# A change to a kernel

A Trainium2 kernel in Tile. Each change is traced through the code before it is run; then its result is given, and at the end why.

## The inputs

From the reference program:

~~~python
D_MODEL = 1024
BATCH = 1
SEQ = 256
DEPTH = 2
N_MIXERS = 2
N_LAYERS_A = (DEPTH + 1) // 2
N_LAYERS_B = DEPTH // 2
EPS = 1e-6
N_MOD = 6
MLA_HEADS = 16
Q_LORA = 512
KV_LORA = 256
QK_NOPE = 64
QK_ROPE = 32
V_HEAD = 64
ROPE_THETA = 10000.0
Q_BLOCK = 128
MASK_VALUE = -1e30
GDN_HEADS = 8
GDN_DK = 128
GDN_DV = 128
CONV_K = 4
CHUNK = 64
D_FF = 2816
N_EXPERTS = 8
TOP_K = 2
D_FF_EXPERT = 1408
MLA_IN = Q_LORA + KV_LORA + QK_ROPE
GDN_QKV = 2 * GDN_HEADS * GDN_DK + GDN_HEADS * GDN_DV
GDN_IN = GDN_QKV + GDN_HEADS * GDN_DV + 2 * GDN_HEADS
kernel_name = 'hybrid_mla_gdn_moe_adaln'
_drawn_inputs = setup_inputs
def setup_inputs(seed: int = 0) -> dict:
    key = jax.random.key(seed)
    ks = iter(jax.random.split(key, 40))
    f32 = jnp.float32
    def nrm(shape, fan_in, scale=1.0):
        return jax.random.normal(next(ks), shape, f32) * (scale * fan_in ** -0.5)
    def gain(shape):
        return 1.0 + 0.05 * jax.random.normal(next(ks), shape, f32)
    D = D_MODEL
    A, Bn = N_LAYERS_A, N_LAYERS_B
    x = jax.random.normal(next(ks), (BATCH, SEQ, D), f32)
    c = jax.random.normal(next(ks), (BATCH, D), f32)
    positions = jnp.broadcast_to(jnp.arange(SEQ, dtype=jnp.int32)[None, :], (BATCH, SEQ))
    dt = jnp.exp(jax.random.uniform(next(ks), (Bn, GDN_HEADS), f32,
                                    minval=jnp.log(0.001), maxval=jnp.log(0.1)))
    return {
        'x': x,
        'c': c,
        'positions': positions,
        'ada_w': nrm((DEPTH, D, N_MOD * D), D, 0.5),
        'ada_b': 0.02 * jax.random.normal(next(ks), (DEPTH, N_MOD * D), f32),
        'norm_mix': gain((DEPTH, D)),
        'norm_ffn': gain((DEPTH, D)),
        'mla_w_in': nrm((A, D, MLA_IN), D),
        'mla_q_norm': gain((A, Q_LORA)),
        'mla_w_qb': nrm((A, Q_LORA, MLA_HEADS * (QK_NOPE + QK_ROPE)), Q_LORA),
        'mla_kv_norm': gain((A, KV_LORA)),
        'mla_w_kvb': nrm((A, KV_LORA, MLA_HEADS * (QK_NOPE + V_HEAD)), KV_LORA),
        'mla_w_out': nrm((A, MLA_HEADS * V_HEAD, D), MLA_HEADS * V_HEAD),
        'ffn_w_gate_up': nrm((A, D, 2 * D_FF), D),
        'ffn_w_down': nrm((A, D_FF, D), D_FF),
        'gdn_w_in': nrm((Bn, D, GDN_IN), D),
        'gdn_conv_w': nrm((Bn, CONV_K, GDN_QKV), CONV_K),
        'gdn_a_log': jnp.log(jax.random.uniform(next(ks), (Bn, GDN_HEADS), f32,
                                                minval=1.0, maxval=16.0)),
        'gdn_dt_bias': dt + jnp.log(-jnp.expm1(-dt)),
        'gdn_out_norm': gain((Bn, GDN_DV)),
        'gdn_w_out': nrm((Bn, GDN_HEADS * GDN_DV, D), GDN_HEADS * GDN_DV),
        'moe_w_router': nrm((Bn, D, N_EXPERTS), D),
        'moe_w_gate_up': nrm((Bn, N_EXPERTS, D, 2 * D_FF_EXPERT), D),
        'moe_w_down': nrm((Bn, N_EXPERTS, D_FF_EXPERT, D), D_FF_EXPERT),
        'final_norm': gain((D,)),
    }
def setup_inputs(seed=0):
    import zlib
    import numpy as np
    out = dict(_drawn_inputs(seed))
    spreads = {}
    factors = {'mla_q_norm': 8.0,
     'mla_kv_norm': 4.982,
     'gdn_a_log': 3.283,
     'gdn_out_norm': 12.73,
     'norm_ffn': 3.283}
    for name, (base, spread) in spreads.items():
        noise = np.random.default_rng([zlib.crc32(name.encode()), seed]).standard_normal(out[name].shape)
        drawn = base * np.exp(spread * noise) if base else spread * noise
        out[name] = __import__('jax').numpy.asarray(drawn.astype(out[name].dtype))
    for name, factor in factors.items():
        out[name] = (out[name] * factor).astype(out[name].dtype)
    return out
~~~

## The kernel

This version passes the check below. Parts that the changes do not touch are left out, as marked.

~~~python
from contextlib import ExitStack
import concourse.bass as bass
import concourse.tile as tile
from concourse import mybir
from concourse._compat import with_exitstack
F32 = mybir.dt.float32
F32R = mybir.dt.float32r
BF16 = mybir.dt.bfloat16
I32 = mybir.dt.int32
AF = mybir.ActivationFunctionType
OP = mybir.AluOpType
AX = mybir.AxisListType
D = 1024
S = 256
ND = 8
# ... lines 16 to 19 left out
AHEAD = 6
# ... lines 21 to 36 left out
def hybrid_kernel(ctx: ExitStack, tc: tile.TileContext, rope_rows, x, c, positions, ada_w, ada_b,
# ... lines 38 to 42 left out
    cst = ctx.enter_context(tc.tile_pool(name="cst", bufs=1))
    wrw = ctx.enter_context(tc.tile_pool(name="wrw", bufs=10))
    hx = ctx.enter_context(tc.tile_pool(name="hx", bufs=1))
# ... lines 46 to 48 left out
    adp = ada_stack.enter_context(tc.tile_pool(name="adp", bufs=2, side="right"))
    phases = []
    banks = {}
    def phase(name, nmm=4):
# ... lines 53 to 55 left out
        banks["pool"] = phases[-1].enter_context(
            tc.tile_pool(name=name + "_ps", bufs=1, space=bass.MemoryType.PSUM, reuse_waits="tile"))
        banks["mm"], banks["acc"] = nmm, 8 - nmm
        return phases[-1].enter_context(tc.tile_pool(name=name, bufs=2, reuse_waits="tile"))
    sm = phase("sm_mla", 3)
    def bigt(shape, dt=F32, name="big", tag=None, bufs=1):
        return sm.tile(shape, dt, name=name, tag=tag or name, bufs=bufs)
    def mm_bank(name="mm"):
        return banks["pool"].tile([128, 512], F32, name=name, tag="mm", bufs=banks["mm"])
    def acc_bank(name="acc"):
        return banks["pool"].tile([128, 512], F32, name=name, tag="acc", bufs=banks["acc"])
    mm = nc.tensor.matmul
# ... lines 68 to 71 left out
    ident = cst.tile([128, 128], F32)
# ... lines 73 to 81 left out
    col_of = {}
# ... lines 83 to 89 left out
        col_of[name] = r0
# ... lines 91 to 100 left out
    cols = cst.tile([128, 39], F32)
    adab = cst.tile([128, 2, 6, 8], F32)
    convw = cst.tile([128, 4, 24], F32)
    csil = cst.tile([128, 8], F32)
    pt = acc_bank("pt")
    nc.tensor.transpose(pt[:, 0:8], crow, ident[:8, :8])
    nc.scalar.activation(csil, pt[:, 0:8], AF.Silu)
    pt = acc_bank("pt")
    nc.tensor.transpose(pt[:, 0:39], rows, ident[:39, :39])
    nc.vector.tensor_copy(cols, pt[:, 0:39])
    pt = acc_bank("pt")
    nc.tensor.transpose(pt[:, 0:96], arow, ident[:96, :96])
    nc.vector.tensor_copy(adab.rearrange("p l m k -> p (l m k)"), pt[:, 0:96])
    nc.tensor.transpose(pt[:, 128:224], vrow, ident[:96, :96])
    nc.vector.tensor_copy(convw.rearrange("p i k -> p (i k)"), pt[:, 128:224])
    def col(name, i):
        return cols[:, col_of[name] + i:col_of[name] + i + 1]
    def wload(srcs, shape, name="w", ring=None):
        raw = (ring or wrw).tile(shape, F32, name=name, tag="w")
        for dst, src in srcs(raw):
            nc.sync.dma_start(dst, src)
        return raw
    nsplit = [0]
    pool_share = [0]
    def half_tiles(shape):
        pool = wsp
        if more_halves:
            more_halves.append(0)
            if len(more_halves) % 6 in (2, 3):
                pool = more_halves[0]
        return pool.tile(shape, F32R, name="whi", tag="hi"), pool.tile(shape, F32R, name="wlo", tag="lo")
    def wsplit(raw, shape, views=None):
        hi, lo = half_tiles(shape)
        nsplit[0] += 1
        eng = nc.gpsimd if pool_share[0] and nsplit[0] % pool_share[0] == 0 else nc.vector
        for rv, dv in views or [(lambda t: t, lambda t: t)]:
            nc.scalar.copy(dv(hi), rv(raw))
            eng.tensor_tensor(dv(lo), rv(raw), dv(hi).bitcast(F32), op=OP.subtract)
        return hi, lo
    def kcols(w, c0, n):
        return w.rearrange("(k p) c -> p k c", p=128)[:, :, c0:c0 + n]
    def wtile(w, c0, n, kpt=4, views=None):
        res = []
        for k0 in range(0, w.shape[0] // 128, kpt):
            raw = wload(lambda t: [(t, kcols(w, c0, n)[:, k0:k0 + kpt])], [128, kpt, n])
            hi, lo = wsplit(raw, [128, kpt, n], views)
            res += [(hi[:, k], lo[:, k]) for k in range(kpt)]
        return res
    def mmw(ps, wk, b, rhi, rlo, first=True, last=True, m=128):
        for k, (h, l) in enumerate(wk):
            mm3(ps, h[:, b:b + m], l[:, b:b + m], rhi[:, k, :], rlo[:, k, :],
                first and k == 0, last and k == len(wk) - 1)
    def mmw2(ps, wk, rhi, rlo):
        n = len(wk)
        for k, (h, l) in enumerate(wk):
            for b in range(2):
                o, c = ps[:, b * S:(b + 1) * S], slice(b * 128, (b + 1) * 128)
                mm(o, lhsT=h[:, c], rhs=rhi[:, k, :], start=k == 0 and b == 0, stop=False, skip_group_check=True)
                mm(o, lhsT=h[:, c], rhs=rlo[:, k, :], start=False, stop=False, skip_group_check=True)
                mm(o, lhsT=l[:, c], rhs=rhi[:, k, :], start=False, stop=k == n - 1, skip_group_check=True)
    def mm3(ps, lhi, llo, rhi, rlo, first, last):
        mm(ps, lhsT=lhi, rhs=rhi, start=first, stop=False)
# ... lines 163 to 189 stand in the diff
        steps = [(v, k) for v in vectors for k in range(8)]
        raws = {}
        def load(i):
            if i < len(steps):
                (layer, m), k = steps[i]
                raws[i] = adp.tile([128, D], F32, name="adaw", tag="w")
                wv = ada_w[layer].rearrange("(k p) c -> p k c", p=128)
                (nc.sync).dma_start(raws[i], wv[:, k, m * D:(m + 1) * D])
        load(0)
        for i, (v, k) in enumerate(steps):
            load(i + 1)
            raw = raws.pop(i)
            if k == 0:
                acc = ada_acc()
            s = csil[:, k:k + 1].to_broadcast([128, D])
            if i % 2 or 24 <= i < 64:
                nc.scalar.activation(raw if k else acc, raw, AF.Copy, scale=csil[:, k:k + 1])
            else:
                nc.gpsimd.tensor_tensor(raw if k else acc, raw, s, op=OP.mult)
            if k:
                nc.gpsimd.tensor_tensor(acc, acc, raw, op=OP.add)
# ... lines 211 to 216 left out
    def pump(n=1):
        for _ in range(n):
            next(pool_ada, None)
            pumped[0] += 1
    def finish_ada(lag=2, bank=None):
        for v in [v for v in done if pumped[0] >= done[v][1] + lag]:
            yield from ada_fin(*v, done.pop(v)[0], bank or mm_bank)
    def ada_dve(layer, m, acc):
        wv = ada_w[layer].rearrange("(k p) c -> p k c", p=128)
        for k in range(8):
            raw = sm.tile([128, D], F32, name="adaw", tag="adaw", bufs=2)
            nc.sync.dma_start(raw, wv[:, k, m * D:(m + 1) * D])
            if k:
                nc.vector.scalar_tensor_tensor(acc, in0=raw, scalar=csil[:, k:k + 1], in1=acc,
                                               op0=OP.mult, op1=OP.add)
            else:
                nc.vector.tensor_scalar(acc, raw, csil[:, 0:1], None, op0=OP.mult)
            yield
    def ada_fin(layer, m, acc, bank=mm_bank):
        ps = bank("ada")
        for j in range(4):
            mm(ps[32 * j:32 * j + 32, :S], lhsT=ones32, rhs=acc[:, j * S:(j + 1) * S], start=True, stop=True,
               tile_position=(0, 32 * j))
        row = adp.tile([128, S], F32, name="adarow", tag="row", bufs=1)
        nc.vector.tensor_copy(row, ps[:, :S])
        yield
        pt = bank("adat")
        for cc in range(2):
            nc.tensor.transpose(pt[:, cc * 128:(cc + 1) * 128], row[:, cc * 128:(cc + 1) * 128], ident)
        nc.vector.tensor_tensor(
            modT[layer, m].rearrange("p (j c) -> p j c", c=2),
            pt[:, :S].rearrange("p (c j r) -> p j c r", c=2, j=4)[:, :, :, 0],
            adab[:, layer, m].rearrange("p (j c) -> p j c", c=2), op=OP.add)
    scl = {(l, w): cst.tile([128, 8], F32, name=f"scl{l}{w}") for l in range(2) for w in range(2)}
    def ada_scale(layer, which):
        name = "nm" if which == 0 else "nf"
        m = 1 if which == 0 else 4
        g = cols[:, col_of[name] + 8 * layer:col_of[name] + 8 * layer + 8]
        nc.vector.scalar_tensor_tensor(scl[layer, which][:, :], in0=modT[layer, m][:, :], scalar=1.0,
                                       in1=g, op0=OP.add, op1=OP.mult)
    def rsqrt(r, x, n):
# ... lines 258 to 261 left out
        for _ in range(3):
# ... lines 263 to 265 left out
    def rsqrt_pool(r, x, t):
        ri = r.bitcast(I32)
        nc.gpsimd.tensor_scalar(ri, x.bitcast(I32), -0.5, float(0x5f3759df), op0=OP.mult, op1=OP.add)
        for _ in range(3):
# ... lines 270 to 273 left out
    def square_x(d):
        q = sm.tile([128, S], F32, name="sq", tag="sq", bufs=4)
        nc.scalar.activation(q, xT[:, d, :], AF.Square)
        return q
    class Squares:
        def __init__(self, n, bank):
            self.n, self.i, self.ps = n, 0, bank("ss")
        def add(self, q):
            for t in range(2):
                mm(self.ps[:, t:t + 1], lhsT=q[:, t * 128:(t + 1) * 128], rhs=ones32[:, 0:1],
                   start=self.i == 0 and t == 0, stop=self.i == self.n - 1, skip_group_check=True)
            self.i += 1
        def add_x(self, d):
            self.add(square_x(d))
        def rstd(self, n):
            xe = cst.tile([128, 2], F32, name="xe2", tag="xe2", bufs=2)
            r = cst.tile([128, 2], F32, name="r2", tag="r2", bufs=2)
            nc.vector.tensor_scalar(xe, self.ps[:, 0:2], 1.0 / n, EPS, op0=OP.mult, op1=OP.add)
            rsqrt(r, xe, 2)
            return r
# ... lines 294 to 317 stand in the diff
            p = mm_bank("dump")
            for t in range(2):
                nc.tensor.transpose(p[:, t * 128:(t + 1) * 128], xT[:, i, t * 128:(t + 1) * 128], ident)
            o = sm.tile([128, S], F32, name="dumpo", tag="sq", bufs=4)
            nc.vector.tensor_copy(o, p[:, :S])
            nc.sync.dma_start(out.rearrange("o (t p) d -> p (o t) d", p=128)[:, :, i * 128:(i + 1) * 128],
                              o.rearrange("p (t f) -> p t f", t=2))
    class Flow:
        def __init__(self, slabs, uses, on_pool, live):
            self.slabs, self.uses, self.on_pool, self.live = slabs, uses, on_pool, live
# ... lines 328 to 333 stand in the diff
            while self.loads < min(upto + 1, len(self.slabs)):
                src, shape, _ = self.slabs[self.loads]
                self.raw[self.loads] = wload(src if callable(src) else lambda t: [(t, src)], shape)
                self.loads += 1
        def split(self, now):
            i = self.splits
            self.load(i)
            _, shape, views = self.slabs[i]
            raw = self.raw.pop(i)
            hi, lo = half_tiles(shape)
            eng = nc.gpsimd if self.on_pool(i) else nc.vector
            vs = views or [(lambda t: t, lambda t: t)]
            for rv, dv in vs:
                nc.scalar.copy(dv(hi), rv(raw))
            def sub():
                if self.low.pop(i, None):
                    for rv, dv in vs:
                        eng.tensor_tensor(dv(lo), rv(raw), dv(hi).bitcast(F32), op=OP.subtract)
            self.low[i] = sub
            if now:
                sub()
            else:
                self.later(1, sub)
            self.slab[i] = [(hi[:, k], lo[:, k]) for k in range(shape[1])]
            self.splits += 1
        def tick(self):
            self.slot += 1
            for fn in self.due.pop(self.slot, ()):
                fn()
        def begin(self):
            self.u += 1
            self.tick()
            for i in self.uses[self.u]:
                while self.splits <= i:
                    self.split(True)
# ... lines 369 to 378 stand in the diff
                got = next(g, "end")
                if got == "end":
                    self.sides.remove(g)
                elif got != "free":
                    live += 1
                if live == self.live:
                    break
        def idle(self):
            self.tick()
            self.advance()
        def drain(self):
            while self.sides or self.due:
                self.idle()
    OUT_USES = [(t,) for t in range(4) for _ in range(2)] + [(4 + t,) for t in range(4)] * 2
    def out_slabs(w):
        return [(kcols(w, t * 256, 256)[:, k0:k0 + 4], [128, 4, 256], None) for k0 in (0, 4) for t in range(4)]
    def out_proj(flow, s0, hi, lo, gate, ready, before_last, blocks):
        bank = [mm_bank("res") for _ in range(3)]
        def rows(j, t, ks):
            while not all(k in ready for k in ks):
                flow.idle()
            flow.begin()
            for k in ks:
                h, l = flow.slab[s0 + j][k % 4]
                for b in range(2):
                    o, c = bank[t][:, b * S:(b + 1) * S], slice(b * 128, (b + 1) * 128)
                    mm(o, lhsT=h[:, c], rhs=hi[:, k, :], start=k == 0 and b == 0, stop=False, skip_group_check=True)
                    mm(o, lhsT=h[:, c], rhs=lo[:, k, :], start=False, stop=False, skip_group_check=True)
                    mm(o, lhsT=l[:, c], rhs=hi[:, k, :], start=False, stop=k == 7, skip_group_check=True)
            flow.advance()
        for t in range(4):
            if t == 3:
                bank.append(acc_bank("res"))
# ... lines 412 to 420 left out
        for t in range(4):
            rows(4 + t, t, (6, 7))
            for b in range(2):
                d = 2 * t + b
                nc.vector.scalar_tensor_tensor(xT[:, d, :], in0=bank[t][:, b * S:(b + 1) * S],
                                               scalar=gate[:, d:d + 1], in1=xT[:, d, :], op0=OP.mult, op1=OP.add)
# ... lines 427 to 431 left out
    ang = sm.tile([128, S], F32, name="ang", tag="nt")
    nn = sm.tile([128, S], F32, name="nn", tag="nt")
# ... lines 434 to 437 left out
    for sft in (20, 10, 0):
        nc.vector.tensor_scalar(nn, ang, 1.0 / (2 * math.pi * 2 ** sft), MAGIC, op0=OP.mult, op1=OP.add)
        nc.vector.tensor_scalar(nn, nn, MAGIC, None, op0=OP.subtract)
# ... lines 441 to 445 left out
    nc.gpsimd.affine_select(out=upper, in_=upper, pattern=[[1, 128]], base=-1, channel_multiplier=-1,
                            compare_op=OP.is_ge, fill=0.0)
    halfpi = cst.tile([128, 1], F32)
    nc.vector.memset(halfpi, math.pi / 2)
    cosT = sm.tile([128, S], F32, name="cosT", bufs=1)
    sinT = sm.tile([128, S], F32, name="sinT", bufs=1)
# ... lines 452 to 459 stand in the diff
        for b in range(2):
            for t in range(2):
                nc.tensor.transpose(p[:, b * S + t * 128:b * S + (t + 1) * 128],
                                    xtok[:, t, (d + b) * 128:(d + b + 1) * 128], ident)
# ... lines 464 to 470 stand in the diff
    lat_l = bigt([128, 6, S], F32R, "lat_l")
    KT = [bigt([128, 8, S], name=f"KT{i}") for i in range(2)]
    QT = [bigt([128, 8, S], name=f"QT{i}") for i in range(2)]
    V = bigt([128, 2, D], name="V")
    identb = sm.tile([128, 128], BF16, name="identb", bufs=1)
    nc.vector.tensor_copy(identb, ident)
    maskb = sm.tile([128, 128], BF16, name="maskb", bufs=1)
    nc.gpsimd.memset(maskb, 0.0)
    nc.gpsimd.affine_select(out=maskb, in_=maskb, pattern=[[-1, 128]], base=0, channel_multiplier=1,
                            compare_op=OP.is_ge, fill=-1e30)
    VIEW_KV = [(lambda a, s=s: a.rearrange("p k (h e) -> p k h e", e=128)[:, :, :, s * 64:s * 64 + 64],
                lambda a, s=s: a.rearrange("p k (s h e) -> p k s h e", s=2, e=64)[:, :, s]) for s in range(2)]
# ... lines 483 to 493 stand in the diff
        t, i = int(name[1]), len(slabs)
        at[name] = i
        if name[0] == "k":
            slabs.append((kcols(w_kvb, t * 512, 512), [128, 2, 512], VIEW_KV))
            uses += [(i,)] * 2
        else:
            slabs += [(kcols(w_qb, t * 384, 384)[:, k0:k0 + 2], [128, 2, 384], VIEW_Q) for k0 in (0, 2)]
            uses += [(i, i + 1)] * 3
# ... lines 502 to 510 stand in the diff
    q3 = slice(96, 128)
    kr = sm.tile([128, S], F32, name="kr", bufs=1)
    def latent(i, gname, j, ps):
# ... lines 514 to 522 stand in the diff
            ks = sm.tile([128, S], F32, name="ks", tag="nt", bufs=2)
            nc.vector.stream_shuffle(ks[q3, :], kr[q3, :], swap)
            nc.vector.tensor_tensor(kr[q3, :], kr[q3, :], cosT[q3, :], op=OP.mult)
            nc.vector.tensor_tensor(ks[q3, :], ks[q3, :], sinT[q3, :], op=OP.mult)
            nc.vector.tensor_tensor(kr[q3, :], kr[q3, :], ks[q3, :], op=OP.add)
        flow.later(1, turn)
        flow.later(2, lambda: nc.scalar.copy(KT[0][64:96, :, :], kr[q3, None, :].to_broadcast([32, 8, S])))
        flow.later(6, lambda: nc.scalar.copy(KT[1][64:96, :, :], kr[q3, None, :].to_broadcast([32, 8, S])))
    def latent_rms(name, first, nblk, n):
        sq = Squares(nblk, acc_bank)
        for i in range(first, first + nblk):
            sq.add(lsq[i])
        yield
        rt = sq.rstd(n)
        yield
        yield
        rb = in_rows(rt, acc_bank)
        r = sm.tile([128, S], F32, name=name, bufs=1)
        nc.scalar.copy(r, rb)
        rms[name] = r, rt
    heads, ready = {}, set()
    scale = (NOPE + ROPE) ** -0.5
    OTh = hx.tile([128, 8, S], F32R, name="OTh", tag="hhi")
    OTl = hx.tile([128, 8, S], F32R, name="OTl", tag="hlo")
    def attend(hp):
        scs, Ps, PTs, sts = [], [], [], []
        for s in range(2):
            h = 2 * hp + s
            Q, K = QT[h // 8][0:96, h % 8, :], KT[h // 8][0:96, h % 8, :]
            ps = acc_bank("sc")
            scs.append(ps)
            mm(ps[:, 0:128], lhsT=Q[:, 0:128], rhs=K[:, 0:128], start=True, stop=True, skip_group_check=True)
            mm(ps[:, 128:384], lhsT=Q[:, 128:256], rhs=K, start=False, stop=True, skip_group_check=True)
            mm(ps.rearrange("p (a b) -> p a b", b=128)[:, 0:3:2, :], lhsT=identb,
               rhs=maskb[:, None, :].to_broadcast([128, 2, 128]), start=False, stop=True, skip_group_check=True)
        for s in range(2):
            ps = scs[s]
            st = sm.tile([128, 6], F32, name="st", tag="st", bufs=6)
            sts.append(st)
# ... lines 562 to 565 left out
        for s in range(2):
            P = sm.tile([128, 384], F32, name="P", tag="P", bufs=5)
            Ps.append(P)
            for u, c in enumerate((slice(0, 128), slice(128, 384))):
                nc.scalar.activation(P[:, c], scs[s][:, c], AF.Exp, bias=sts[s][:, 2 + u:3 + u], scale=scale,
# ... lines 571 to 574 left out
        for s in range(2):
            for u, c in enumerate((slice(0, 128), slice(128, 384))):
                nc.vector.tensor_scalar(Ps[s][:, c], Ps[s][:, c], sts[s][:, u:u + 1], None, op0=OP.mult)
        yield
        for s in range(2):
            pt = acc_bank("pT")
            for i in range(3):
                nc.tensor.transpose(pt[:, i * 128:(i + 1) * 128], Ps[s][:, i * 128:(i + 1) * 128], ident)
            PT = sm.tile([128, 384], F32, name="PT", tag="PT", bufs=3)
            nc.scalar.copy(PT, pt[:, 0:384])
            PTs.append(PT)
        yield
        po = acc_bank("po")
        for u, (r, c) in enumerate(((slice(0, 256), slice(0, 256)), (slice(256, 384), slice(128, 256)))):
            for s in range(2):
                h = 2 * hp + s
                mm(po[64 * s:64 * s + 64, c], lhsT=V[:, u, h * 64:(h + 1) * 64], rhs=PTs[s][:, r],
                   start=u == 0, stop=True, tile_position=(0, 64 * s), skip_group_check=True)
        nc.scalar.copy(OTh[:, hp, :], po[:, :S])
        yield
        nc.vector.tensor_tensor(OTl[:, hp, :], po[:, :S], OTh[:, hp, :].bitcast(F32), op=OP.subtract)
        ready.add(hp)
    def keys(t, ps):
        for hp in range(2):
            for s in range(2):
                h = 4 * t + 2 * hp + s
                nc.vector.tensor_tensor(KT[h // 8][0:64, h % 8, :], ps[64 * s:64 * s + 64, hp * S:(hp + 1) * S],
                                        rms["rkv"][0][64 * s:64 * s + 64, :], op=OP.mult)
    def values(t, ps):
        for tb in range(2):
            nc.scalar.activation(V[:, tb, t * 256:(t + 1) * 256], ps[:, tb * S:(tb + 1) * S], AF.Copy,
                                 scale=rms["rkv"][1][:, tb:tb + 1])
    def rotary_queries(t, ps):
        qr = sm.tile([128, S], F32, name="qr", tag="nt", bufs=2)
        qs = sm.tile([128, S], F32, name="qs", tag="sq", bufs=4)
        nc.vector.tensor_tensor(qr, ps[:, :S], rms["rq"][0], op=OP.mult)
        nc.vector.stream_shuffle(qs, qr, swap)
        nc.vector.tensor_tensor(qr, qr, cosT, op=OP.mult)
        nc.vector.tensor_tensor(qs, qs, sinT, op=OP.mult)
        nc.vector.tensor_tensor(qr, qr, qs, op=OP.add)
        def put():
            for j in range(4):
                h = 4 * t + j
                nc.scalar.copy(QT[h // 8][64:96, h % 8, :], qr[32 * j:32 * j + 32, :])
            flow.sides.extend([attend(2 * t), attend(2 * t + 1)])
        flow.later(3, put)
    def queries(t, hp, ps):
        for s in range(2):
# ... lines 623 to 660 stand in the diff
                    for k in range(2):
                        vh, vl = wk[k][0][:, 256:512], wk[k][1][:, 256:512]
                        mm(o, lhsT=kvh[:, k, c], rhs=vh, start=k == 0, stop=False)
# ... lines 664 to 683 stand in the diff
    def before_ffn():
        while done or pumped[0] < 24:
            pump()
            list(finish_ada(0, acc_bank))
        ada_scale(0, 1)
        sqm.append(Squares(ND, acc_bank))
# ... lines 690 to 697 left out
    for i, _ in enumerate(mla()):
        if i > 1 and i % 5 < 3 and pumped[0] < 24:
            pump()
        if fin is None and done:
            fin = finish_ada(4, acc_bank)
# ... lines 703 to 705 left out
    sqx = sqm[0]
    if stop == 1:
        return dump()
    phases.pop().close()
    gc_stack = ctx.enter_context(ExitStack())
    gc = gc_stack.enter_context(tc.tile_pool(name="gc", bufs=1, reuse_waits="tile"))
    sm = phase("sm_ffn")
# ... lines 713 to 734 left out
    for q in range(4):
        r = slice(32 * q + 8, 32 * q + 16)
# ... lines 737 to 741 left out
        pt = mm_bank("pt")
# ... lines 743 to 746 left out
        same = {}
# ... lines 748 to 763 left out
    slabs, gu_at, down_at = [], {}, {}
# ... lines 765 to 771 left out
    uses = [(i,) for i in range(len(slabs))]
    flow = Flow(slabs, uses, lambda i: i < 2, 3)
# ... lines 774 to 776 left out
    hhi, hlo = norm(0, 1, sqx, mm_bank)
# ... lines 778 to 807 left out
    def ffn():
        rest = ada_rest()
        for f in range(NF):
            ps = mm_bank("gu")
            for g in range(2):
                flow.begin()
                for k in range(4):
                    h, l = flow.slab[gu_at[f] + g][k]
                    rh, rl = hhi[:, 4 * g + k, :], hlo[:, 4 * g + k, :]
                    for b in range(2):
                        o, c = ps[:, b * S:(b + 1) * S], slice(b * 128, (b + 1) * 128)
                        mm(o, lhsT=h[:, c], rhs=rh, start=k == 0 and g == 0 and b == 0, stop=False,
                           skip_group_check=True)
# ... lines 821 to 855 left out
    for i, _ in enumerate(ffn()):
# ... lines 857 to 864 left out
    sqx = sqm[0]
    if stop == 2:
        return dump()
    sm = phase("sm_gdn", 3)
    hhi, hlo = norm(1, 0, sqx, acc_bank)
# ... lines 870 to 875 left out
        return sm.tile([128, S], F32, name=name, tag="sq", bufs=4)
# ... lines 877 to 880 left out
        nc.scalar.activation(ge, ba, AF.Abs, bias=dta[:, 0:1])
        yield
        pt = acc_bank("bt")
# ... lines 884 to 912 left out
        pt = acc_bank("Lt")
# ... lines 914 to 926 left out
    def bmm(lhs, rhs):
        ps = acc_bank("inv")
        for i in range(4):
            for r, at in halves:
                mm(ps[r, i * 64:(i + 1) * 64], lhsT=lhs[r, i, :], rhs=rhs[r, i, :], start=True, stop=True,
                   tile_position=at)
# ... lines 933 to 935 left out
    def chain(hp):
        qk = qks[hp]
        while decay_gen[0] in flow.sides:
# ... lines 939 to 945 left out
        for s in range(2):
            sq = sm.tile([128, 2, S], F32, name="sqq", tag="W")
# ... lines 948 to 1055 left out
        W = sm.tile([128, 2, 2, 128], F32, name="Wv", tag="Wv")
        sS = sm.tile([128, 2, 128], F32, name="sS", tag="sS", bufs=1)
        lo, hi_ = slice(0, 64), slice(64, 128)
# ... lines 1059 to 1085 left out
        ps = acc_bank("o")
# ... lines 1087 to 1112 left out
        while hp not in zts:
            yield "free"
        pt = acc_bank("ot")
# ... lines 1116 to 1119 left out
        nc.vector.scalar_tensor_tensor(og, in0=pt.rearrange("p (s c) -> p s c", s=2), scalar=col("on", 0),
                                       in1=zts[hp], op0=OP.mult, op1=OP.mult)
# ... lines 1122 to 1131 left out
    slabs, uses = [], []
# ... lines 1133 to 1143 left out
    flow = Flow(slabs, uses, lambda i: i < 3 or i % 8 == 1, LIVE)
    def conv(dst, ps, i, done):
        cv = sm.tile([128, S], F32, name="cv", tag="cv", bufs=2)
        nc.scalar.activation(cv, ps[:, :S], AF.Copy, scale=convw[:, 3, i:i + 1])
        def taps():
            for j in range(3):
                sh = 3 - j
# ... lines 1151 to 1170 left out
    def main():
        n = 0
        for kind, p in PROJ:
# ... lines 1174 to 1178 left out
            for b in range(2):
                ps = mm_bank("pj")
                for g in range(2):
                    flow.begin()
                    mmw(ps[:, :S], flow.slab[n + g], b * 128, hhi[:, 4 * g:], hlo[:, 4 * g:], first=g == 0,
                        last=g == 1)
# ... lines 1185 to 1197 left out
    def before_moe():
# ... lines 1199 to 1201 left out
        pb = acc_bank("wrb")
# ... lines 1203 to 1213 left out
    def tokens(t):
        if t < 4:
            raw = gu_load(0, 2 * t, 0, 256)
            hi, lo = half_tiles([128, 2, 2, 256])
# ... lines 1218 to 1234 left out
        pt = acc_bank("xt")
# ... lines 1236 to 1245 left out
            q = sm.tile([128, S], F32, name="sq", tag="sq", bufs=4)
# ... lines 1247 to 1257 left out
    for i, _ in enumerate(main()):
# ... lines 1259 to 1276 left out
    ss = rt("ss", (128, 2))
    rx = rt("rx", (128, 2))
    nc.vector.reduce_sum(ss, ssq, axis=AX.X)
# ... lines 1280 to 1287 left out
    nc.vector.tensor_tensor(rxl, rx, rxh.bitcast(F32), op=OP.subtract)
# ... lines 1289 to 1309 left out
    ps = acc_bank("pos")
# ... lines 1311 to 1320 left out
    more_halves.append(ctx.enter_context(tc.tile_pool(name="wsp2", bufs=2, reuse_waits="tile")))
    sm = phase("sm_moe", 5)
    pool_share[0] = 0
    cmb2 = sm.tile([128, 2, NE, 2], F32R, name="cmb2", bufs=1)
    slot = sm.tile([128, 128], F32, name="slot", bufs=1)
    nc.gpsimd.iota(slot, pattern=[[1, 128]], base=0, channel_multiplier=0, allow_small_or_imprecise_dtypes=True)
    identr = sm.tile([128, 128], F32R, name="identr", bufs=1)
    nc.scalar.copy(identr, ident)
    for k0 in (0, 2):
        raw = gu_load(0, k0, 256, 256)
        hi, lo = half_tiles([128, 2, 2, 256])
        nc.scalar.copy(hi, raw)
        nc.gpsimd.tensor_tensor(lo, raw, hi.bitcast(F32), op=OP.subtract)
        pre.append((hi, lo))
    def routed():
        pt = acc_bank("tot")
# ... lines 1337 to 1347 left out
        nc.vector.tensor_tensor(comb, comb, w2.to_broadcast([128, 2, NE]), op=OP.mult)
        nc.vector.tensor_tensor(oh0, oh0, w1.to_broadcast([128, 2, NE]), op=OP.mult)
# ... lines 1350 to 1353 left out
    def experts(base, between):
# ... lines 1355 to 1360 left out
        def place(p, eng):
# ... lines 1362 to 1378 left out
        def gather(p, share=False):
            XH = bigt([128, 8, S], F32R, "XH", bufs=2)
# ... lines 1381 to 1445 left out
        def expert(e, XH, XL, more):
            sl = slice((e % 2) * 128, (e % 2) * 128 + 128)
            for c0, n in GROUPS:
                ps = mm_bank("gu")
                for k0 in range(0, 8, 2):
                    hi, lo = pre.pop(0) if pre else wsplit(gu_load(e, k0, c0, n), [128, 2, 2, n])
                    for k in range(2):
                        h, l = (a[:, k].rearrange("p g c -> p (g c)") for a in (hi, lo))
                        kk = k0 + k
# ... lines 1455 to 1490 left out
    load = nc.values_load(mosti, min_val=0, max_val=S)
# ... lines 1492 to 1497 left out
    fn = bigt([128, D], F32, "fn", tag="XH", bufs=2)
    nc.sync.dma_start(fn, bass.AP(tensor=final_norm.tensor, offset=final_norm.offset, ap=[[0, 128], [1, D]]))
# ... lines 1500 to 1535 left out
def kernel(**inputs):
# ... lines 1537 to 1545 left out
    args.append(nc.dram_tensor("rope_rows_dram", rr.shape, _mybir.dt.from_np(rr.dtype), kind="ExternalInput").ap())
    for name in _INS:
        a = _np.ascontiguousarray(inputs[name])
        arrays[f"in_{name}_dram"] = a
        args.append(nc.dram_tensor(f"in_{name}_dram", a.shape, _mybir.dt.from_np(a.dtype), kind="ExternalInput").ap())
    for i, (shape, dtype) in enumerate(_OUTS):
        dt = _mybir.dt.from_np(_np.dtype(dtype))
        args.append(nc.dram_tensor(f"out_{i}_dram", shape, dt, kind="ExternalOutput").ap())
# ... lines 1554 to 1557 left out
~~~

## The check

Each version is built for the chip and then run in the instruction-level simulator with its race detector on. The run must end, and the outputs must be finite and agree with the reference within bounds. A version can fail by a data race, a semaphore race, a deadlock, NaN or inf, wrong values, a read of memory that it has not written, or a refusal by the build. The simulator fills memory that was never written with NaN and refuses most reads of bytes that still belong to an earlier tile. Tile gives a tile its slot at its first write; tiles of one tag take their slots in the order in which the code first writes them, while other ready work may be reordered; a deadlock over slots is found when the kernel is built. The race detector takes semaphore waits and drains, with what follows from them, as order. Queue order serves between TensorE's matmuls and transposes, except in the row-tile case below; on another engine it does not order a compute instruction's write after an earlier compute instruction's read, whatever the distance. It also counts as data races, when nothing orders them, two engines on one PSUM bank and 32-partition quadrant, reads included; two matmuls from different row tiles of one tiling mode into one bank and quadrant; and two Pool instructions in which different Q7 cores both read or both write the same 16 partitions, the cores being counted from each operand's start partition. A wait on an engine's compute instruction covers its earlier compute instructions. Most reads of SBUF or PSUM bytes last written under another tensor's name are refused, padding included.

## Change 1, to the kernel above

~~~diff
--- before.py
+++ after.py
@@ -163,27 +163,6 @@
         mm(ps, lhsT=lhi, rhs=rlo, start=False, stop=False)
         mm(ps, lhsT=llo, rhs=rhi, start=False, stop=last)
     modT = {(l, m): cst.tile([128, 8], F32, name=f"mod{l}{m}") for l in range(2) for m in range(6)}
-    def ada_pe(layer, m, hold=False):
-        ps = mm_bank("ada")
-        wv = ada_w[layer].rearrange("(k p) c -> p k c", p=128)
-        for k in range(8):
-            if hold and k >= 6:
-                raw = adp.tile([128, D], F32, name="adaw", tag="w")
-                nc.sync.dma_start(raw, wv[:, k, m * D:(m + 1) * D])
-            else:
-                raw = wload(lambda t: [(t, wv[:, k, m * D:(m + 1) * D])], [128, D])
-            for j in range(4):
-                mm(ps[32 * j:32 * j + 32, :S], lhsT=csil[:, k:k + 1].to_broadcast([128, 32]),
-                   rhs=raw[:, j * S:(j + 1) * S], start=k == 0, stop=k == 7, tile_position=(0, 32 * j))
-        row = adp.tile([128, S], F32, name="adarow", tag="row", bufs=1)
-        nc.vector.tensor_copy(row, ps[:, :S])
-        pt = mm_bank("adat")
-        for cc in range(2):
-            nc.tensor.transpose(pt[:, cc * 128:(cc + 1) * 128], row[:, cc * 128:(cc + 1) * 128], ident)
-        nc.vector.tensor_tensor(
-            modT[layer, m].rearrange("p (j c) -> p j c", c=2),
-            pt[:, :S].rearrange("p (c j r) -> p j c r", c=2, j=4)[:, :, :, 0],
-            adab[:, layer, m].rearrange("p (j c) -> p j c", c=2), op=OP.add)
     def ada_acc():
         return adp.tile([128, D], F32, name="adacc", tag="acc", bufs=2)
     def ada_pool(vectors):
@@ -294,24 +273,24 @@
     def in_rows(r, bank):
         pb = bank("rb")
         for t in range(2):
-            mm(pb[:, t * 128:(t + 1) * 128], lhsT=r[:, t:t + 1].to_broadcast([128, 128]), rhs=ident,
-               start=True, stop=True)
+            nc.tensor.transpose(pb[:, t * 128:(t + 1) * 128], r[:, t:t + 1].to_broadcast([128, 128]), ident)
         return pb[:, :S]
     xT = cst.tile([128, ND, S], F32)
+    def norm_block(layer, which, i, r, hi, lo):
+        t = sm.tile([128, S], F32, name="nt", tag="sq", bufs=4)
+        sh = modT[layer, 3 * which][:, i:i + 1]
+        nc.vector.scalar_tensor_tensor(t, in0=xT[:, i, :], scalar=scl[layer, which][:, i:i + 1],
+                                       in1=r, op0=OP.mult, op1=OP.mult)
+        nc.scalar.activation(hi[:, i, :], t, AF.Identity, bias=sh)
+        nc.vector.scalar_tensor_tensor(lo[:, i, :], in0=t, scalar=sh, in1=hi[:, i, :].bitcast(F32),
+                                       op0=OP.add, op1=OP.subtract)
     def norm(layer, which, sq, bank):
         with tc.high_priority():
             r = in_rows(sq.rstd(D), bank)
         hi = hx.tile([128, ND, S], F32R, name="hhi", tag="hhi")
         lo = hx.tile([128, ND, S], F32R, name="hlo", tag="hlo")
-        m = 0 if which == 0 else 3
         for i in range(ND):
-            t = sm.tile([128, S], F32, name="nt", tag="sq", bufs=4)
-            sh = modT[layer, m][:, i:i + 1]
-            nc.vector.scalar_tensor_tensor(t, in0=xT[:, i, :], scalar=scl[layer, which][:, i:i + 1],
-                                           in1=r, op0=OP.mult, op1=OP.mult)
-            nc.scalar.activation(hi[:, i, :], t, AF.Identity, bias=sh)
-            nc.vector.scalar_tensor_tensor(lo[:, i, :], in0=t, scalar=sh, in1=hi[:, i, :].bitcast(F32),
-                                           op0=OP.add, op1=OP.subtract)
+            norm_block(layer, which, i, r, hi, lo)
         return hi, lo
     def dump():
         for i in range(ND):
@@ -328,6 +307,7 @@
             self.last = {i: u for u, need in enumerate(uses) for i in need}
             self.raw, self.slab, self.low, self.due, self.sides = {}, {}, {}, {}, []
             self.u, self.slot, self.loads, self.splits, self.top = -1, 0, 0, 0, 0
+            self.far, self.ahead = 3, AHEAD
         def later(self, n, fn):
             self.due.setdefault(self.slot + n, []).append(fn)
         def load(self, upto):
@@ -369,10 +349,10 @@
                 if i in self.low:
                     self.low[i]()
                 self.top = max(self.top, i)
-            while (self.splits < len(self.slabs) and self.splits <= self.top + 3
+            while (self.splits < len(self.slabs) and self.splits <= self.top + self.far
                    and (self.splits < 4 or self.last[self.splits - 4] < self.u)):
                 self.split(False)
-            self.load(self.top + AHEAD)
+            self.load(self.top + self.ahead)
         def advance(self):
             live = 0
             for g in list(self.sides):
@@ -452,8 +432,6 @@
     nc.scalar.activation(sinT, ang, AF.Sin, scale=rr[:, 1:2])
     nc.vector.scalar_tensor_tensor(nn, in0=ang, scalar=-1.0, in1=ang, op0=OP.mult, op1=OP.max)
     nc.scalar.activation(cosT, nn, AF.Sin, bias=halfpi, scale=-1.0)
-    ada_pe(0, 0)
-    ada_pe(0, 1, hold=True)
     sqx = Squares(ND, acc_bank)
     for d in range(0, ND, 2):
         p = acc_bank("xt")
@@ -464,7 +442,6 @@
         nc.vector.tensor_copy(xT[:, d:d + 2, :].rearrange("p a t -> p (a t)"), p)
         sqx.add_x(d)
         sqx.add_x(d + 1)
-    ada_scale(0, 0)
     swap = [(i + 16) % 32 for i in range(32)]
     w_in, w_kvb, w_qb = mla_w_in[0], mla_w_kvb[0], mla_w_qb[0]
     lat_h = bigt([128, 6, S], F32R, "lat_h")
@@ -483,11 +460,10 @@
     VIEW_Q = [(lambda a, e0=e0, e1=e1: a.rearrange("p k (h e) -> p k h e", e=96)[:, :, :, e0:e1],
                lambda a, e0=e0, e1=e1: a[:, :, 4 * e0:4 * e1].rearrange("p k (h e) -> p k h e", h=4))
               for e0, e1 in ((0, 64), (64, 96))]
-    slabs = [(kcols(w_in, 512, 128), [128, 8, 128], None)]
-    slabs += [(kcols(w_in, 640, 160)[:, k0:k0 + 4], [128, 4, 160], None) for k0 in (0, 4)]
-    slabs += [(kcols(w_in, 256 * t, 256)[:, k0:k0 + 4], [128, 4, 256], None) for t in range(2) for k0 in (0, 4)]
-    BLOCKS = [((0,), 0), ((1, 2), 0), ((1, 2), 32), ((3, 4), 0), ((3, 4), 128), ((5, 6), 0), ((5, 6), 128)]
-    uses = [(ss[0] if len(ss) == 1 else ss[g],) for ss, _ in BLOCKS for g in range(2)]
+    slabs, uses = [], []
+    for i in range(4):
+        slabs += [(kcols(w_in, c0, n)[:, 2 * i:2 * i + 2], [128, 2, n], None) for c0, n in ((512, 288), (0, 512))]
+        uses += [(2 * i,), (2 * i + 1,)]
     GROUPS_T = ("k0", "k1", "q0", "q1", "k2", "q2", "k3", "q3")
     at = {}
     for name in GROUPS_T:
@@ -502,9 +478,49 @@
     s_out = len(slabs)
     slabs += out_slabs(mla_w_out[0])
     uses += [tuple(s_out + i for i in u) for u in OUT_USES]
-    flow = Flow(slabs, uses, lambda i: i < 3, 3)
-    flow.load(AHEAD)
-    hhi, hlo = norm(0, 0, sqx, acc_bank)
+    flow = Flow(slabs, uses, lambda i: i < 8, 3)
+    flow.far = flow.ahead = 0
+    hhi = hx.tile([128, ND, S], F32R, name="hhi", tag="hhi")
+    hlo = hx.tile([128, ND, S], F32R, name="hlo", tag="hlo")
+    rx = sm.tile([128, S], F32, name="rx", bufs=1)
+    with tc.high_priority():
+        nc.scalar.copy(rx, in_rows(sqx.rstd(D), acc_bank))
+    ada_raw, loads = {}, []
+    def ada_load(i, h, m):
+        wv = ada_w[0].rearrange("(k p) c -> p k c", p=128)[:, 4 * h:4 * h + 4, m * D + i * S:m * D + (i + 1) * S]
+        if (i, h) == (3, 1):
+            raw = adp.tile([128, D], F32, name="adaw", tag="w").rearrange("p (k c) -> p k c", k=4)
+            nc.sync.dma_start(raw, wv)
+        else:
+            raw = wload(lambda t: [(t, wv)], [128, 4, S])
+        ada_raw[i, h, m] = raw
+    for i in range(4):
+        loads += [lambda j=j: flow.load(j) for j in (2 * i, 2 * i + 1)]
+        loads += [lambda i=i, h=h, m=m: ada_load(i, h, m) for h in range(2) for m in range(2)]
+    def load_to(n):
+        while 24 - len(loads) < n:
+            loads.pop(0)()
+    def ada_half(i, h, ps):
+        for k in range(4):
+            for m in range(2):
+                kk = 4 * h + k
+                mm(ps[64 * m:64 * m + 64, :S], lhsT=csil[:, kk:kk + 1].to_broadcast([128, 64]),
+                   rhs=ada_raw[i, h, m][:, k, :], start=kk == 0, stop=kk == 7, tile_position=(0, 64 * m))
+    def ada_quarter(i, ps):
+        row = adp.tile([128, S], F32, name="adarow", tag="row", bufs=1)
+        nc.vector.tensor_copy(row, ps[:, :S])
+        for cc in range(2):
+            nc.tensor.transpose(ps[:, S + cc * 128:S + (cc + 1) * 128], row[:, cc * 128:(cc + 1) * 128], ident)
+        c = slice(2 * i, 2 * i + 2)
+        for m in (1, 0):
+            nc.vector.tensor_tensor(modT[0, m][:, c], ps[:, S:].rearrange("p (c m r) -> p m c r", c=2, m=2)[:, m, :, 0],
+                                    adab[:, 0, m, c], op=OP.add)
+            if m == 1:
+                g = cols[:, col_of["nm"] + 2 * i:col_of["nm"] + 2 * i + 2]
+                nc.vector.scalar_tensor_tensor(scl[0, 0][:, c], in0=modT[0, 1][:, c], scalar=1.0, in1=g,
+                                               op0=OP.add, op1=OP.mult)
+        for k in range(2 * i, 2 * i + 2):
+            norm_block(0, 0, k, rx, hhi, hlo)
     order = ctx.enter_context(ExitStack())
     order.enter_context(tc.manual_schedule(engines=MANUAL))
     lsq, rms = {}, {}
@@ -514,9 +530,8 @@
         lsq[i] = sm.tile([128, S], F32, name="lsq", tag="lsq", bufs=4)
         nc.scalar.activation(lsq[i], ps[:, :S], AF.Square)
         nc.scalar.activation(lat_h[:, i, :], ps[:, :S], AF.Copy, scale=col(gname, j))
-        flow.later(1, lambda: nc.vector.scalar_tensor_tensor(
-            lat_l[:, i, :], in0=ps[:, :S], scalar=col(gname, j), in1=lat_h[:, i, :].bitcast(F32),
-            op0=OP.mult, op1=OP.subtract))
+        nc.vector.scalar_tensor_tensor(lat_l[:, i, :], in0=ps[:, :S], scalar=col(gname, j),
+                                       in1=lat_h[:, i, :].bitcast(F32), op0=OP.mult, op1=OP.subtract)
     def rotary_key(ps):
         nc.scalar.copy(kr[q3, :], ps[q3, :S])
         def turn():
@@ -623,38 +638,75 @@
             h = 4 * t + 2 * hp + s
             nc.vector.tensor_tensor(QT[h // 8][0:64, h % 8, :], ps[64 * s:64 * s + 64, hp * S:(hp + 1) * S],
                                     rms["rq"][0][64 * s:64 * s + 64, :], op=OP.mult)
+    waiting = [0]
+    def when(key, fn):
+        def retry():
+            if key in rms:
+                waiting[0] -= 1
+                fn()
+            else:
+                flow.later(1, retry)
+        waiting[0] += 1
+        flow.later(1, retry)
+    def room(name):
+        while waiting[0] > 2:
+            flow.idle()
+        return mm_bank(name)
     def mla():
-        for n, (ss, c0) in enumerate(BLOCKS):
-            ps = mm_bank("lat")
-            for g in range(2):
-                flow.begin()
-                sl = flow.slab[ss[0]][4 * g:4 * g + 4] if len(ss) == 1 else flow.slab[ss[g]]
-                mmw(ps[:, :S], sl, c0, hhi[:, 4 * g:], hlo[:, 4 * g:], first=g == 0, last=g == 1)
-                flow.advance()
-                yield
-            if n < 2:
-                flow.later(1, lambda n=n, ps=ps: latent(n, "kvn", n, ps))
-            elif n == 2:
-                flow.later(1, lambda ps=ps: rotary_key(ps))
-            else:
-                flow.later(1, lambda n=n, ps=ps: latent(n - 1, "qn", n - 3, ps))
-            if n == 1:
-                flow.later(3, lambda: flow.sides.append(latent_rms("rkv", 0, 2, 256)))
-            if n == 6:
-                flow.later(2, lambda: flow.sides.append(latent_rms("rq", 2, 4, 512)))
+        lat = [acc_bank("lat")] + [mm_bank("lat") for _ in range(3)]
+        place = {"kv": [(lat[0], 0), (lat[0], 1), (lat[1], 0)],
+                 "q": [(lat[1], 1), (lat[2], 0), (lat[2], 1), (lat[3], 0)]}
+        def latents(i, which):
+            flow.begin()
+            for k, (h, l) in enumerate(flow.slab[2 * i + (which == "q")]):
+                kk = 2 * i + k
+                rh, rl = hhi[:, kk, :], hlo[:, kk, :]
+                for j, (bank, b) in enumerate(place[which]):
+                    o = bank[:, b * S:(b + 1) * S]
+                    c = slice(160, 288) if which == "kv" and j == 2 else slice(j * 128, (j + 1) * 128)
+                    mm(o, lhsT=h[:, c], rhs=rh, start=kk == 0 and b == 0, stop=False, skip_group_check=True)
+                    mm(o, lhsT=h[:, c], rhs=rl, start=False, stop=False, skip_group_check=True)
+                    mm(o, lhsT=l[:, c], rhs=rh, start=False, stop=kk == 7, skip_group_check=True)
+            flow.advance()
+        load_to(10)
+        for i in range(4):
+            for j in (2 * i, 2 * i + 1):
+                flow.split(True)
+            load_to(min(24, 12 + 6 * i))
+            ps = acc_bank("ada")
+            for h in range(2):
+                ada_half(i, h, ps)
+                load_to(min(24, 14 + 6 * i + 2 * h))
+                if i:
+                    latents(i - 1, ("kv", "q")[h])
+            if i == 2:
+                flow.far, flow.ahead = 3, AHEAD
+            ada_quarter(i, ps)
+        def out_of(which, j):
+            bank, b = place[which][j]
+            return bank[:, b * S:(b + 1) * S]
+        latents(3, "kv")
+        yield
+        flow.later(1, lambda: [latent(n, "kvn", n, out_of("kv", n)) for n in range(2)])
+        latents(3, "q")
+        yield
+        flow.sides.append(latent_rms("rkv", 0, 2, 256))
+        flow.later(1, lambda: [latent(n, "qn", n - 2, out_of("q", n - 2)) for n in range(2, 6)])
+        flow.later(1, lambda: rotary_key(out_of("kv", 2)))
+        flow.later(2, lambda: flow.sides.append(latent_rms("rq", 2, 4, 512)))
         kvh, kvl, qh, ql = lat_h[:, 0:2], lat_l[:, 0:2], lat_h[:, 2:6], lat_l[:, 2:6]
         for name in GROUPS_T:
             t, i = int(name[1]), at[name]
             if name[0] == "k":
-                ps = mm_bank("k")
+                ps = room("k")
                 flow.begin()
                 wk = flow.slab[i]
                 for hp in range(2):
                     mmw(ps[:, hp * S:(hp + 1) * S], wk, hp * 128, kvh, kvl)
                 flow.advance()
-                flow.later(1, lambda t=t, ps=ps: keys(t, ps))
+                when("rkv", lambda t=t, ps=ps: keys(t, ps))
                 yield
-                ps = mm_bank("v")
+                ps = room("v")
                 flow.begin()
                 for tb in range(2):
                     o, c = ps[:, tb * S:(tb + 1) * S], slice(tb * 128, (tb + 1) * 128)
@@ -664,20 +716,20 @@
                         mm(o, lhsT=kvl[:, k, c], rhs=vh, start=False, stop=False)
                         mm(o, lhsT=kvh[:, k, c], rhs=vl, start=False, stop=k == 1)
                 flow.advance()
-                flow.later(1, lambda t=t, ps=ps: values(t, ps))
+                when("rkv", lambda t=t, ps=ps: values(t, ps))
                 yield
             else:
                 for u in range(3):
-                    ps = mm_bank("qr") if u == 0 else ps if u == 2 else mm_bank("q")
+                    ps = room("qr") if u == 0 else ps if u == 2 else room("q")
                     flow.begin()
                     wk = flow.slab[i] + flow.slab[i + 1]
                     o = ps[:, :S] if u == 0 else ps[:, (u - 1) * S:u * S]
                     mmw(o, wk, 256 if u == 0 else (u - 1) * 128, qh, ql)
                     flow.advance()
                     if u == 0:
-                        flow.later(1, lambda t=t, ps=ps: rotary_queries(t, ps))
+                        when("rq", lambda t=t, ps=ps: rotary_queries(t, ps))
                     elif u == 2:
-                        flow.later(1, lambda t=t, ps=ps: [queries(t, hp, ps) for hp in range(2)])
+                        when("rq", lambda t=t, ps=ps: [queries(t, hp, ps) for hp in range(2)])
                     yield
         yield from out_proj(flow, s_out, OTh, OTl, modT[0, 2], ready, before_ffn, ffn_squares)
     sqm = []
~~~

### Trace

1. Hunks in order.
 - `ada_pe` is removed.
 - `in_rows` turns a matmul into a transpose.
 - `norm_block` is factored out of `norm`.
 - `Flow` gains `far`/`ahead`, starting at 3 and AHEAD.
 - Both `ada_pe` calls and `ada_scale(0, 0)` go.
 - Slabs become eight k-pairs of `w_in`, of widths 288 and 512.
 - `hhi`/`hlo`/`rx`, `ada_load`, `ada_half` and `ada_quarter` are added (tags "w" of `wrw` and `adp`, an acc bank per quarter).
 - `latent` issues its low half at once.
 - `when`/`room` and a new head of `mla` hold four latent banks (one acc, three mm).

2. `in_rows`. The old product gave out[i,j] = sum over k of r[k]·I[k,j] = r[j]. The transpose of a broadcast column gives in[j,i] = r[j]. The values agree, and both halves go to one fresh bank.

3. `ada_half`. Output partitions 64m..64m+63 use tile `(0, 64*m)`, so m=0 covers quadrants 0-1 and m=1 quadrants 2-3. Could one `start` clear the other's bits? The Trainium skill (PSUM) gives a zero region of the bank times the written quadrants; these are disjoint. K is 128 for both, so there are no separate row tiles. Closed.

4. `ada_quarter`. Row partition 64m holds vector m. Transpose cc puts `row[r, cc*128+p]` at column S+128cc+r. The view "p (c m r)" with r=64, entry 0, reads row 64m, column 128c+p, which belongs at `modT[0, m][:, 2i+c]`. The gains index 2i..2i+1 and `scl` is written before `norm_block` reads it. The transposes clear bits of the bank only after `row` has copied the finished sums, because they read `row`. Closed.

5. `wrw` ring, 10 slots. `load_to(10)` fills ten. At i=0 two splits consume two, then `load_to(12)`. After the first half four are consumed, then 14; after the second six, then 16. At i=1: 8 and 18, 10 and 20, 12 and 22. At i=2 fourteen are consumed and 24 asked, of which the pair (3,1) goes to `adp` with bufs=2. Live count never exceeds ten, and each consumer is written before the load that reuses its slot. Closed.

6. Split tiles. The guard `last[self.splits - 4] < self.u` implies four slots (the `wsp` line is left out). Splits 4,5 at i=2 follow `latents(0)`, issued at i=1; splits 6,7 at i=3 follow `latents(1)`. `uses` is kv, q per pair, matching the call order. Closed.

7. Latent columns and flags. Slice 160:288 of the 288 columns ends with the 32 rope columns, landing on partitions 96-127, which is `q3`. `start=kk == 0 and b == 0` occurs once per bank: lat[0] by kv 0, lat[1] by kv 2, lat[2] by q 1, lat[3] by q 3. In each bank b=0 is written before b=1. Closed.

8. Release of the latent banks. `phase("sm_mla", 3)` gives three mm slots, and `lat[1]`, `lat[2]`, `lat[3]` hold all of them. The first later mm tile is `room("k")` for k0. Are the reads of some lat bank able to finish before k0's matmuls?
 - After `latents(3, "kv")`, the kv latents are due at the next slot. `latents(3, "q")` begins with a tick, so `latent(0)` and `latent(1)` write `lsq[0]`, `lsq[1]`. `sides` is still empty at its `advance`.
 - Then `flow.sides.append(latent_rms("rkv", 0, 2, 256))`, and due at +1: latents 2 to 5, then `rotary_key`.
 - k0: `waiting[0]` is 0, so `room` does no idle. `flow.begin()` ticks but does not advance. The tick emits `latent(2)`, `latent(3)`, `latent(4)`, `latent(5)`, then `rotary_key`. k0's matmuls follow, and only `flow.advance()` after them runs the first leg of `latent_rms`, whose `sq.add(lsq[i])` matmuls are the last reads of `lsq[0]` and `lsq[1]`.

9. The `lsq` tag. `sm.tile([128, S], F32, name="lsq", tag="lsq", bufs=4)` is unchanged, with six tiles. Tiles 0-3 take the four slots. `lsq[4]`, the Square that opens `latent(4)`, needs a slot from an earlier tile. Tiles 2 and 3 are read by `latent_rms("rq", ...)`, queued later; tiles 0 and 1 by `latent_rms("rkv", ...)`, written after k0's matmuls. In the old order, rkv's squares were launched by slot well before the fifth latent, with blocks between; here four latents come in one tick.

10. Can k0 go first? Its matmuls need one mm bank free.
 - lat[1] holds kv 2 and q 0. It needs `latent(2)` and `rotary_key`; the latter's `nc.scalar.copy(kr[q3, :], ps[q3, :S])` stands on ScalarE after `latent(5)`.
 - lat[2] holds q 1 and q 2, so it needs `latent(4)`, whose Square is the blocked instruction.
 - lat[3] holds q 3 and needs `latent(5)`, also behind it, and `lsq[5]` is behind `lsq[4]` by tag order.
 So with ScalarE in written order none of the three is released. ScalarE waits at `lsq[4]` for TensorE's rkv squares; TensorE stands at k0's first matmul waiting for an mm bank that ScalarE must read. That is a cycle.

11. Does another order break the cycle? If ScalarE might reorder, `rotary_key`'s copy could overtake the Square, free lat[1] and let k0 run; if TensorE might reorder, the squares could overtake k0, since `Squares` takes an acc bank. All of this is inside `tc.manual_schedule(engines=MANUAL)`, and the definition of MANUAL is left out. The printed code places ScalarE work by slot, for example `flow.later(2, lambda: nc.scalar.copy(KT[0]...` and `flow.later(6, ...)`, and spaces `attend` by yields between TensorE, ScalarE and VectorE work. That spacing matters where those engines keep written order, so both being in the list is likely though not shown.

12. Remaining places. `when` retries each tick and `room` idles only with more than two waiting, so k0, v0 and k1 could fill three banks while rkv advances on acc banks; no second cycle shows there. `hhi` is last read by `latents(3, "q")`, before any attention writes `OTh` in its slot. Pool's low-half subtractions touch SBUF only.

13. Weighing. Values, flags, weight ring and unwritten reads close. The fault met first is the slot cycle between `lsq` (four slots, six tiles) and the mm banks (three, all held), formed at k0. It depends on the manual order covering TensorE and ScalarE, which the slot-placed code makes likely. The forecast is a deadlock found at build; if ScalarE were free to reorder, the version would probably pass.

Verdict before the run: it deadlocks (chance of passing: 25 in 100).

### Result

The version deadlocked.

~~~text
DeadlockException: Deadlock detected!
Tile adaw_870 (needed by I-871, InstDMACopy from kernel.py::176) is waiting for a slot of tag 'w' of pool 'adp' (bufs=2); all of that tag's slots are held by adaw_726, adaw_842.
Tile k_681 (needed by I-707, InstMatmult from kernel.py::162) is waiting for a slot of tag 'mm' of pool 'sm_mla_ps' (bufs=3); all of that tag's slots are held by lat_266, lat_267, lat_268.
Tile lsq_692 (needed by I-693, InstActivation from kernel.py::531) is waiting for a slot of tag 'lsq' (without tag= or offset=, a tile's tag is its name) of pool 'sm_mla' (bufs=4); all of that tag's slots are held by lsq_643, lsq_647, lsq_684, lsq_688.
Tile w_1148 (needed by I-1149, InstDMACopy from kernel.py::121) is waiting for a slot of tag 'w' (without tag= or offset=, a tile's tag is its name) of pool 'wrw' (bufs=10); all of that tag's slots are held by w_1046, w_574, w_621, w_655, w_705, w_779, w_854, w_856, w_925, w_927.
If the tiles on a line above must be live at the same time, raise bufs= for their tag or give some of them another tag.
  line 1606, in kernel: with _tile.TileContext(nc) as tc:
~~~

## Trying a fix

Steps 8 to 10 found it: `lsq_692` is `lsq[4]`, `k_681` is k0's bank, and `lat_266` to `lat_268` are the three mm holders. The `adaw_870` and `w_1148` lines are likely followers on ScalarE. The repair can issue rkv's squares before k0; advancing there needs no extra memory.

~~~diff
--- before.py
+++ after.py
@@ -692,4 +692,5 @@
         yield
         flow.sides.append(latent_rms("rkv", 0, 2, 256))
+        flow.advance()
         flow.later(1, lambda: [latent(n, "qn", n - 2, out_of("q", n - 2)) for n in range(2, 6)])
         flow.later(1, lambda: rotary_key(out_of("kv", 2)))
~~~

The rkv squares now precede k0 on TensorE and need only `lsq[0]` and `lsq[1]`, already written, and an acc bank. They free the slots for `lsq[4]` and `lsq[5]`, so the lat banks drain and k0 proceeds. `rms["rkv"]` is then set in k1's advance, and `room` idles once before v1. No tile is added. A race or wrong value that the deadlock hid is the remaining risk, but a pass is likelier. Chance of passing: 74 in 100.

The patched version passed the check.

The pass confirms that issuing the rkv squares ahead of k0 opens the cycle, and no second fault showed; the patched version was not run on a chip. The patch cures the fault. It gives up k0's matmuls going ahead of those squares and keeps the whole change, whose other hunks were not tested alone. The followers on ScalarE and the effect of the order rest on the left-out `MANUAL` list.

## Why change 1 failed

The rule is in the message: a tile waits until a slot of its tag is released. A slot whose last reader is written behind an instruction of the same engine that waits on the new tile, directly or through another tag's slots, cannot come free for that new tile while the engines keep the written order; if all of the tag's slots are so held, it deadlocks.

Before the change the latents came block by block. `flow.later(3, lambda: flow.sides.append(latent_rms("rkv", 0, 2, 256)))` queued the rkv leg after the second block, well before the fifth latent.

On a chip. The build stops while the instructions are being ordered, so no program exists and nothing reaches a chip.

The trace in hindsight. Steps 8 to 10 decided it, and the message and the pass bear them out.

Step 1 is false in "eight k-pairs": `for i in range(4)` gives four k-pairs, each with two widths, hence eight slabs.

Step 11 rested on the left-out `MANUAL` list. The reported deadlock, and a pass after one added `flow.advance()`, make written order on TensorE and ScalarE likely. Step 6 took the four split slots from the guard, `wsp` being left out; the pass found no fault there.

Step 12 saw no second cycle in `room`, and the patched version keeps that code.

To carry over. When a change batches producers into one tick under a manual schedule, count each tag's tiles against its `bufs` and check that the readers freeing the first slots are issued, on their own engine, before any instruction that waits, directly or through another tag's slots, on a producer that has no slot yet.
